# A change to a kernel

A Trainium2 kernel in raw Bass. Each change is traced through the code before it is run; then its result is given, and at the end why.

## The inputs

From the reference program:

~~~python
D_MODEL = 1024
BATCH = 1
SEQ = 1024
DEPTH = 2
CHUNK = 64
HEAD_DIM = 64
N_MIXERS = 2
SWA_Q_HEADS = 16
SWA_KV_HEADS = 4
SWA_WINDOW = 128
SWA_WIN_CHUNKS = SWA_WINDOW // CHUNK
FOX_HEADS = 16
FOX_QBLOCK = 128
D_FF = -(-8 * D_MODEL // (3 * 256)) * 256
ROPE_THETA = 10000.0
RMS_EPS = 1e-6
NEG_INF = -1e30
N_A_LAYERS = (DEPTH + 1) // 2
N_B_LAYERS = DEPTH // 2
kernel_name = "hybrid_swa_sink_fox_trunk"
_drawn_inputs = setup_inputs
def setup_inputs(seed: int = 0) -> dict:
    key = jax.random.key(seed)
    ks = jax.random.split(key, 16)
    f32 = jnp.float32
    D = D_MODEL
    swa_in_w = (SWA_Q_HEADS + 2 * SWA_KV_HEADS) * HEAD_DIM
    fox_in_w = 3 * FOX_HEADS * HEAD_DIM + FOX_HEADS
    x = jax.random.normal(ks[0], (BATCH, SEQ, D), f32)
    norm_mix = 1.0 + 0.05 * jax.random.normal(ks[1], (DEPTH, D), f32)
    norm_ffn = 1.0 + 0.05 * jax.random.normal(ks[2], (DEPTH, D), f32)
    swa_w_in = jax.random.normal(ks[3], (N_A_LAYERS, D, swa_in_w), f32) * D ** -0.5
    swa_sinks = jax.random.normal(ks[4], (N_A_LAYERS, SWA_Q_HEADS), f32)
    swa_w_out = jax.random.normal(ks[5], (N_A_LAYERS, SWA_Q_HEADS * HEAD_DIM, D), f32) * (SWA_Q_HEADS * HEAD_DIM) ** -0.5
    fox_w_in = jax.random.normal(ks[6], (N_B_LAYERS, D, fox_in_w), f32) * D ** -0.5
    fox_f_bias = (jnp.linspace(1.0, 6.0, FOX_HEADS, dtype=f32)[None, :]
                  + 0.1 * jax.random.normal(ks[7], (N_B_LAYERS, FOX_HEADS), f32))
    fox_w_out = jax.random.normal(ks[8], (N_B_LAYERS, FOX_HEADS * HEAD_DIM, D), f32) * (FOX_HEADS * HEAD_DIM) ** -0.5
    ffn_w_gate_up = jax.random.normal(ks[9], (DEPTH, D, 2 * D_FF), f32) * D ** -0.5
    ffn_w_down = jax.random.normal(ks[10], (DEPTH, D_FF, D), f32) * D_FF ** -0.5
    norm_final = 1.0 + 0.05 * jax.random.normal(ks[11], (D,), f32)
    return {"x": x, "norm_mix": norm_mix, "norm_ffn": norm_ffn,
            "swa_w_in": swa_w_in, "swa_sinks": swa_sinks, "swa_w_out": swa_w_out,
            "fox_w_in": fox_w_in, "fox_f_bias": fox_f_bias, "fox_w_out": fox_w_out,
            "ffn_w_gate_up": ffn_w_gate_up, "ffn_w_down": ffn_w_down,
            "norm_final": norm_final}
def setup_inputs(seed=0):
    import zlib
    import numpy as np
    out = dict(_drawn_inputs(seed))
    spreads = {}
    factors = {'swa_sinks': 8.0}
    for name, (base, spread) in spreads.items():
        noise = np.random.default_rng([zlib.crc32(name.encode()), seed]).standard_normal(out[name].shape)
        drawn = base * np.exp(spread * noise) if base else spread * noise
        out[name] = __import__('jax').numpy.asarray(drawn.astype(out[name].dtype))
    for name, factor in factors.items():
        out[name] = (out[name] * factor).astype(out[name].dtype)
    return out
~~~

## The kernel

This version passes the check below. Parts that the changes do not touch are left out, as marked.

~~~python
import numpy as np
from contextlib import ExitStack
import concourse.bass as bass
from concourse import mybir
FP32 = mybir.dt.float32
F32R = mybir.dt.float32r
BF16 = mybir.dt.bfloat16
ALU = mybir.AluOpType
ACT = mybir.ActivationFunctionType
AX = mybir.AxisListType
P = 128
SEQ = 1024
D = 1024
KD = D // P
TT = SEQ // P
HALF = SEQ // 2
# ... lines 17 to 20 left out
FOX_H = 16
# ... lines 22 to 26 left out
FOX_IN = 3 * FOX_H * HD // P
# ... lines 28 to 30 left out
def trunk(nc, x, norm_mix, norm_ffn, swa_w_in, swa_sinks, swa_w_out, fox_w_in, fox_f_bias, fox_w_out,
          w_gate_up, w_down, norm_final, rope, masks, out):
    ctx = ExitStack()
    with ctx:
        base = (nc.sbuf_base + 63) // 64 * 64
        def at(name, kib, shape, dt=FP32):
            return nc.alloc_sbuf_tensor_at(name, shape, dt, offset=base + int(kib * 1024))
# ... lines 38 to 42 left out
        h_hi = at("h_hi", 32, [P, KD, SEQ], F32R)
        h_lo = at("h_lo", 64, [P, KD, SEQ], F32R)
# ... lines 45 to 59 left out
        o_hi = [at(f"o_hi{h}", (172, 140)[h], [P, KD, HALF], F32R) for h in range(2)]
        o_lo = [at(f"o_lo{h}", (188, 156)[h], [P, KD, HALF], F32R) for h in range(2)]
# ... lines 62 to 66 left out
        gate = [at(f"gate{i}", 140 + 4 * i, [FOX_H, SEQ]) for i in range(8)]
# ... lines 68 to 71 left out
        rstd_lin = at("rstd", 176, [P, SEQ])
        ssq_start = at("ssq_start", 196, [P, SEQ])
        ssq_lin = at("ssq_lin", 112, [P, SEQ])
        ssq_ffn = at("ssq_ffn", 120, [P, SEQ])
        work_a = at("work_a", 152, [P, SEQ])
        work_b = at("work_b", 156, [P, SEQ])
        work_c = at("work_c", 180, [P, SEQ])
        start_h = [at(f"start_h{i}", 168 + 4 * i, [P, KD, P]) for i in range(2)]
# ... lines 80 to 86 stand in the diff
        a_sum = [at(f"a_sum{i}", 48 + 2 * i, [P, KH, P]) for i in range(4)]
        a_hi = [at(f"a_hi{i}", 56 + 4 * i, [P, KH, P], F32R) for i in range(7)]
        a_lo = [at(f"a_lo{i}", 58 + 4 * i, [P, KH, P], F32R) for i in range(7)]
        p1_keep = at("p1_keep", 84, [P, HALF])
        p5_keep = at("p5_keep", 86, [P, HALF])
        p57_keep = at("p57_keep", 88, [P, HALF])
        u2_keep = at("u2_keep", 90, [P, HALF])
# ... lines 94 to 97 left out
        b_hi = [at(f"b_hi{i}", B_AT[i], [P, KH, HALF], F32R) for i in range(7)]
        b_lo = [at(f"b_lo{i}", B_LO[i], [P, KH, HALF], F32R) for i in range(7)]
        b_full = [None, None] + [at(f"b_full{i}", 100 if i == 2 else B_LO[i], [P, KH, HALF]) for i in range(2, 7)]
        n00, n10, n01 = [at(f"n{w}", k0, [P, KH, HALF]) for w, k0 in (("00", 124), ("10", 132), ("01", 92))]
# ... lines 102 to 122 left out
        f_bias = small("f_bias", [FOX_H, 1])
# ... lines 124 to 126 left out
        neg_max = [small(f"neg_max{i}", [P, GQ]) for i in range(6)]
        psum_l = [small(f"psum_l{i}", [P, GQ]) for i in range(6)]
        sink_e = [small(f"sink_e{i}", [P, GQ]) for i in range(4)]
        inv_l = [small(f"inv_l{i}", [P, GQ]) for i in range(6)]
        eps_c = small("eps_c", [P, 1])
# ... lines 132 to 140 stand in the diff
        bank = [psum[:, i * HALF:(i + 1) * HALF] for i in range(8)]
        x_scr = nc.dram_tensor("x_scr", [P, KD, SEQ], FP32).ap()
        swa_qk = [nc.dram_tensor(f"swa_qk_{w}", [(SWA_Q + SWA_KV) * HD, SEQ], FP32).ap() for w in ("hi", "lo")]
        swa_v = [nc.dram_tensor(f"swa_v_{w}", [SWA_KV // 2 * P, TT, P], FP32).ap() for w in ("hi", "lo")]
        fox_qk = [nc.dram_tensor(f"fox_qk_{w}", [2 * FOX_H * HD, SEQ], FP32).ap() for w in ("hi", "lo")]
        fox_v = [nc.dram_tensor(f"fox_v_{w}", [FOX_H // 2 * P, TT, P], FP32).ap() for w in ("hi", "lo")]
        hid_scr = nc.dram_tensor("hid_scr", [P, FT, SEQ], FP32).ap()
        cum_scr = nc.dram_tensor("cum_scr", [FOX_H, SEQ], FP32).ap()
# ... lines 149 to 188 left out
        gate_w = sem("gate_w")
        gate_mm = sem("gate_mm")
        gate_v = sem("gate_v")
# ... lines 192 to 239 left out
        def norm_cols(part):
            t = norm_tiles(part)
            return slice(t[0], t[-1] + 1)
        def prod_at(r, i):
            return (prod_a, 2 * r + i + 1) if i < 2 else (prod_b, 5 * r + i - 1)
        def prod_bank(q, i):
            return bank[4 * q + P_BANK[i]]
# ... lines 247 to 257 left out
        def out_bank(t):
            b = (0, 2, 6)[t % 3]
            return psum[:, b * HALF:b * HALF + D]
        def half(h):
            return slice(h * HALF, (h + 1) * HALF)
# ... lines 263 to 265 left out
        class Attention:
            def __init__(self, name):
                self.name, self.fox = name, name == "fox"
                self.units = FOX_H if self.fox else SWA_KV
# ... lines 270 to 305 left out
            def bank_of(self, u, e, s, j):
# ... lines 307 to 309 left out
                return bank[self.turns[f % n]], ago
# ... lines 311 to 314 left out
        T_BANKS = (4, 5, 7)
        O_BANK = 6
        swa, fox = Attention("swa"), Attention("fox")
        cum_in = [sem(f"fox_cum_in{e}") for e in range(2)]
        fox_moved = sem("fox_moved")
        fox_joined = sem("fox_joined")
# ... lines 321 to 327 stand in the diff
            return None if last else (2 * pi + 2, 0, i - 2 * a.steps)
        def a_done(a, pi, i, first):
            if i < 0:
                return None
            if i == 0:
                return None if first else (2 * pi - 1, 1, a.steps - 1, pi - 1)
# ... lines 334 to 337 left out
        def rows(e):
            return slice(e * HD, (e + 1) * HD)
        def fox_w(t):
            return (t + 1) * P
        def fox_at(t):
            return {1: P, 3: HALF}.get(t, 0)
# ... lines 344 to 365 left out
        def _(sp):
# ... lines 367 to 379 left out
            def load_qk(a, u, e):
                hi, lo = a.qk
                wait(sp, a.qk_done, a.steps * (u - 1))
                if a.fox:
                    q_hi, q_lo, k = fox_operands(u, e)[:3]
                    for r in range(2):
                        sp.dma_start(q_hi[rows(r), :].bitcast(FP32), hi[bass.ds(u * HD, HD), :]).then_inc(a.qk_in[e], 16)
                        sp.dma_start(k[rows(r), :].bitcast(FP32), a.qk[r][bass.ds((FOX_H + u) * HD, HD), :])\
                            .then_inc(a.qk_in[e], 16)
                        sp.dma_start(q_lo[rows(r), :].bitcast(FP32), lo[bass.ds(u * HD, HD), :]).then_inc(a.qk_in[e], 16)
                    wait(sp, a.max_done, a.steps * (u - 1))
                    sp.dma_start(cum_all[e][:, :], cum_scr[bass.ds(u, 1), :].to_broadcast([P, SEQ])).then_inc(cum_in[e], 16)
                    return
                load_q(a, u, e)
                load_k(a, u, e)
# ... lines 395 to 399 left out
            def load_k(a, u, e):
                at0 = slice((SWA_Q + u) * HD, (SWA_Q + u + 1) * HD)
# ... lines 402 to 404 left out
            def load_v(a, u, e, pi):
                wait(sp, a.pv_done, a.groups * (u - 1))
                if a.fox:
                    for r in range(2):
                        sp.dma_start(fox_operands(u, e)[3][:, :, rows(r)].bitcast(FP32),
                                     a.v[r][bass.ds(pi * P, P), :, rows(e)])\
                            .then_inc(a.v_in[e], 16)
                    return
                for src, dst in zip(a.v, (v_hi, v_lo)):
                    for r in range(2):
                        sp.dma_start(dst[e][:, :, rows(r)].bitcast(FP32), src[u // 2 * P:(u // 2 + 1) * P, :, rows(u % 2)])\
                            .then_inc(a.v_in[e], 16)
            def load_unit(a, u, e, pi):
                load_qk(a, u, e)
                load_v(a, u, e, pi)
# ... lines 420 to 479 left out
            def attention_loads(a):
                if a.fox:
                    sp.wait_ge(gate_stored, 16)
                    sp.wait_ge(stored[0], 16 * SWA_IN + 32 * (FOX_H + 2) // 2)
                    load_unit(a, 0, 0, 0)
                else:
# ... lines 486 to 496 stand in the diff
                            load_unit(a, 2 * pi + e, e, pi)
                else:
                    for u in range(2, a.units):
                        load_unit(a, u, u % 2, u // 2)
                k = 2 if a.fox else 0
# ... lines 502 to 535 left out
            f0 = 3 * FOX_H * HD
            sp.dma_start(wf_raw[:, :, :], w_in_view["fox"][:, :, f0:f0 + FOX_H]).then_inc(gate_in, 16)
# ... lines 538 to 552 left out
        def _(pool):
            nc.gpsimd.memset(ones[:, :], 1.0).then_inc(ones_ready, 1)
            def norm_probs(a, u, e, s):
# ... lines 556 to 558 left out
                if a.fox:
                    for i, t in enumerate(a.tiles[s]):
                        sc = score[sl][:, fox_at(t):fox_at(t) + fox_w(t)]
                        last = nc.gpsimd.tensor_tensor(sc, sc, inv_l[sl][:, i:i + 1].to_broadcast([P, fox_w(t)]),
                                                       ALU.mult)
                    last.then_inc(a.norm_done, 1)
                else:
                    w0 = 0 if s else P
                    sc = score[sl][:, :].rearrange("p (g w) -> p g w", g=GQ)[:, :, w0:]
                    nc.gpsimd.tensor_tensor(sc, sc, inv_l[sl][:, :].unsqueeze(2).to_broadcast([P, GQ, 2 * P - w0]),
                                            ALU.mult).then_inc(a.norm_done, 1)
# ... lines 570 to 581 left out
            def weight_sums(r, q):
# ... lines 583 to 585 left out
                for n, (dst, in0, in1, op) in enumerate(((0, a10, a11, ALU.add), (1, a00, a10, ALU.subtract),
                                                         (2, a_sum[0][:, :, :], a00, ALU.subtract),
                                                         (3, a01, a_sum[2][:, :, :], ALU.subtract))):
                    wait(pool, a_low, NP * (r - 1) + 3 + n)
                    wait(pool, a_summed, 4 * r + n)
                    nc.gpsimd.tensor_tensor(a_sum[dst][:, :, :], in0, in1, op).then_inc(a_summed, 1)
# ... lines 592 to 596 left out
            def sum_squares_out(g):
                used = SQ_USED[g]
                for j in range(2 * KD):
# ... lines 600 to 604 left out
                    if m == 0:
                        nc.gpsimd.tensor_copy(ssq_ffn[:, half(h)], sq_ffn[j % 2][:, :]).then_inc(sq_used, 1)
                    else:
                        nc.gpsimd.tensor_tensor(ssq_ffn[:, half(h)], ssq_ffn[:, half(h)], sq_ffn[j % 2][:, :], ALU.add)\
                            .then_inc(sq_used, 1)
                    used += 1
            def sum_squares(g):
                def pair(i, first):
                    for p in range(2):
                        for h in range(2):
# ... lines 615 to 617 left out
                            if first and p == 0:
                                nc.gpsimd.tensor_copy(ssq_lin[:, half(h)], sq_lin[h][:, :]).then_inc(sq_used, 1)
                            else:
                                nc.gpsimd.tensor_tensor(ssq_lin[:, half(h)], ssq_lin[:, half(h)], sq_lin[h][:, :], ALU.add)\
# ... lines 622 to 625 left out
            def rope_cosine(c):
                pool.wait_ge(evac_done, 2 * c + 2)
                wait(pool, c_ready, c)
                nc.gpsimd.tensor_tensor(rope_part[:, :], work_a[:, :], rope_cos[:, :], ALU.mult).then_inc(cos_done, 1)
            for t in range(TT):
                pool.wait_ge(start_copy, t + 1)
                xs = x_t[:, :, t * P:(t + 1) * P]
                nc.gpsimd.tensor_tensor(start_sq[:, :, t * P:(t + 1) * P], xs, xs, ALU.mult).then_inc(start_square, 1)
# ... lines 634 to 648 left out
        def _(act):
            def high(c, p):
                act.wait_ge(w_loaded[p], 8 * (c - p) + 16)
                wait(act, mm_done, 2 * c - 2)
                nc.scalar.activation(w_hi[p][:, :, :], w_raw[p][:, :, :], ACT.Copy).then_inc(w_high, 1)
            def d_high(c, p):
                act.wait_ge(w_loaded[p], 8 * (c - p) + 16)
                wait(act, mm_done, 2 * c - 2)
                nc.scalar.activation(dw_hi[p][:, :, :], dw_raw[p][:, :, :], ACT.Copy).then_inc(w_high, 1)
# ... lines 658 to 662 left out
            def norm_spread(k, part=None):
                rstd = rstd_ffn if k % 2 else rstd_lin
                for h in range(2) if part is None else (part,):
                    act.wait_ge(bc_done, 2 * k + h + 1)
                    nc.scalar.activation(rstd[:, half(h)], bank[6 + h], ACT.Copy).then_inc(rstd_ready, 1)
            def part_high_of(p, before, scale, s, value):
                act.wait_ge(s, value)
                wait(act, stored[p], 16 * (before - p))
                nc.scalar.activation(part_hi[p][:, :], work_c[:, :], ACT.Copy, scale=scale).then_inc(part_high, 1)
            def value_high_of(p, before, t_before):
                act.wait_ge(stored[p], 16 * (before - p))
                for h in range(2):
                    act.wait_ge(part_t, 2 * t_before + h + 1)
                    nc.scalar.activation(part_hi[p][:, half(h)], bank[4 + h], ACT.Copy).then_inc(value_high, 1)
# ... lines 677 to 703 left out
            def probs_high(a, u, e, s):
# ... lines 705 to 707 left out
                for j, blocks in enumerate(a.blocks[s]):
# ... lines 709 to 715 left out
                    else:
                        nc.scalar.activation(swa_p_hi[par][:, blocks, :], tb, ACT.Copy).then_inc(a.ph_done, 1)
            def result_high(a, u, e, s, pi):
                g = a.group(s)
                pb = bank[O_BANK]
                if a.fox:
                    act.wait_ge(fox_joined, a.groups * u + g + 1)
                    apart(act)
                    nc.scalar.activation(o_hi[g // 2][rows(e), bass.ds(pi, 1), g % 2 * 2 * P:(g % 2 + 1) * 2 * P],
                                         joint[g % 2][rows(e), :].unsqueeze(1), ACT.Copy).then_inc(a.oh_done, 1)
# ... lines 726 to 764 left out
            def update_out(c0, g, layer):
                k, r0 = g + 1, FT * layer
                for j in range(2 * KD):
# ... lines 768 to 775 left out
                    nc.scalar.activation(sq_ffn[j % 2][:, :], x_t[:, m, half(h)], ACT.Square).then_inc(sq_done, 1)
# ... lines 777 to 788 left out
            def update_ffn(c0, k, c_next=None):
                def pair(i, ahead):
                    for p in range(2):
                        c, m = c0 + 2 * i + p, 2 * i + p
                        for h in range(2):
                            act.wait_ge(evac_done, 2 * c + h + 1)
                            apart(act)
                            dst = (h_hi if c_next else x_fin)[:, bass.ds(m, 1), half(h)]
# ... lines 797 to 808 left out
            def weight_high(r, q, i):
# ... lines 810 to 814 left out
                nc.scalar.activation(a_hi[i][:, :, :], a_block(q, i), ACT.Copy).then_inc(a_high, 1)
            def block_high(layer, i):
# ... lines 817 to 821 left out
                nc.scalar.activation(b_hi[i][:, :, :], src[:, :, :], ACT.Copy).then_inc(b_high, 1)
            def set_high_of(dst, src):
                nc.scalar.activation(dst, src, ACT.Copy).then_inc(set_high, 1)
# ... lines 825 to 829 left out
            def products_act(r, q, first=False, last=False, layer=0, c0=0):
# ... lines 831 to 833 left out
                nc.scalar.activation(p1_keep[:, :], bk(0), ACT.Copy).then_inc(p1_kept, 1)
# ... lines 835 to 838 left out
                nc.scalar.activation(gate_out[q][:, half(0)], gate_out[q][:, half(0)], ACT.Silu).then_inc(silu_done, 1)
                act.wait_ge(*prod_at(r, 2))
                wait(act, p57_kept, r)
                nc.scalar.activation(p5_keep[:, :], bk(2), ACT.Copy).then_inc(p5_kept, 1)
# ... lines 843 to 851 left out
                nc.scalar.activation(u2_keep[:, :], bk(4), ACT.Copy).then_inc(u2_kept, 1)
# ... lines 853 to 858 left out
                nc.scalar.activation(gate_out[q][:, half(1)], gate_out[q][:, half(1)], ACT.Silu).then_inc(silu_done, 1)
# ... lines 860 to 899 left out
            def start_high(t):
                act.wait_ge(start_gain, t + 1)
                nc.scalar.activation(h_hi[:, :, t * P:(t + 1) * P], start_h[t % 2][:, :, :], ACT.Copy)\
                    .then_inc(start_hi, 1)
            for t in range(TT):
                ps = psum[:, t % 2 * D:(t % 2 + 1) * D].rearrange("p (k q) -> p k q", q=P)
                act.wait_ge(xin_t, t + 1)
                nc.scalar.activation(x_t[:, :, t * P:(t + 1) * P], ps, ACT.Copy).then_inc(start_copy, 1)
# ... lines 908 to 936 left out
            act.wait_ge(x_stored, 16)
            attention(swa)
            update_out(C_O0, 0, 0)
            ffn(0, C_F0, 1)
            update_ffn(C_F0 + 2 * KD, 1, C_A1)
# ... lines 942 to 948 stand in the diff
                    c = C_A1 + m
                    high(c + 2, p)
                    if not (first and p == 0):
# ... lines 952 to 960 stand in the diff
            act.wait_ge(gate_v, GATE_STEPS)
            act.dma_start(cum_scr[:, :], gate[7][:, :]).then_inc(gate_stored, 16)
            with act.Fori(4, 8) as i:
                fox_in_pair(i, 1.0)
            def value_pair(i, first=False):
# ... lines 966 to 977 left out
            store_value(1, SWA_IN + FOX_IN - 1, fox_v, FOX_H // 2 - 1)
# ... lines 979 to 985 left out
            for t in range(1, TT, 2):
                act.wait_ge(out_t, t + 1)
                nc.scalar.activation(out_tile[t][:, :], out_bank(t), ACT.Copy, scale=nat_y[:, t:t + 1])\
# ... lines 989 to 992 left out
        def _(dve):
            V = nc.vector
            def low(c, p):
                dve.wait_ge(w_high, c + 1)
                V.tensor_tensor(w_lo[p][:, :, :], w_raw[p][:, :, :], w_hi[p][:, :, :].bitcast(FP32), ALU.subtract)\
                    .then_inc(w_split, 1)
            def d_low(c, p):
                dve.wait_ge(w_high, c + 1)
                V.tensor_tensor(dw_lo[p][:, :, :], dw_raw[p][:, :, :], dw_hi[p][:, :, :].bitcast(FP32), ALU.subtract)\
# ... lines 1002 to 1007 left out
            def norm_factor(k, part=None):
# ... lines 1009 to 1011 left out
                step(V.tensor_scalar(v, bank[5][:, c], 1.0 / D, EPS, ALU.mult, ALU.add))
                step(V.reciprocal(y, y))
                step(V.tensor_tensor(t, y, y, ALU.mult))
                step(V.tensor_tensor(t, t, v, ALU.mult))
                step(V.tensor_scalar(t, t, -0.5, 1.5, ALU.mult, ALU.add))
                step(V.tensor_tensor(y, y, t, ALU.mult))
                assert newton_at[0] == NEWTON_STEPS * (seq + 1)
            def norm_diag(k, part=None):
# ... lines 1020 to 1022 left out
                V.tensor_tensor(diag[:, c, :], ident[:, :].unsqueeze(1).to_broadcast([P, n, P]),
                                nat_y[:, c].unsqueeze(2).to_broadcast([P, n, P]), ALU.mult).then_inc(diag_done, 1)
            def scale_half(c, h, dst, src):
                dve.wait_ge(mm_done, 2 * c + h + 1)
                V.tensor_tensor(dst[:, half(h)], src, rstd_lin[:, half(h)], ALU.mult).then_inc(evac_done, 1)
            def part_low_of(p, n, scale):
                dve.wait_ge(part_high, n + 1)
                V.scalar_tensor_tensor(out=part_lo[p][:, :], in0=work_c[:, :], scalar=scale,
                                       in1=part_hi[p][:, :].bitcast(FP32), op0=ALU.mult, op1=ALU.subtract)\
                    .then_inc(part_low, 1)
            def value_strip(c, p, before, t_before):
                dve.wait_ge(part_low, before)
                for h in range(2):
                    scale_half(c, h, work_c, bank[2 * p + h])
                low(c + 2, p)
                for h in range(2):
                    dve.wait_ge(value_high, 2 * t_before + h + 1)
                    last = V.tensor_tensor(part_lo[p][:, half(h)], bank[4 + h], part_hi[p][:, half(h)].bitcast(FP32),
                                           ALU.subtract)
                last.then_inc(part_low, 1)
            def scores(a, u, e, s):
                n = a.count(u, s)
                sl = a.ring(e, s)
                ps = psum[:, s % 2 * SEQ:(s % 2 + 1) * SEQ]
                dve.wait_ge(a.qk_done, n + 1)
                if a.fox:
# ... lines 1049 to 1051 left out
                    for i, t in enumerate(a.tiles[s]):
                        here = slice(fox_at(t), fox_at(t) + fox_w(t))
                        last = V.tensor_tensor_reduce(out=score[sl][:, here], in0=ps[:, here],
                                                      in1=cum_all[e][:, 0:fox_w(t)],
                                                      scale=SCALE, scalar=3.0e38, op0=ALU.add, op1=ALU.min,
# ... lines 1057 to 1063 left out
                V.scalar_tensor_tensor(out=neg_max[sl][:, :], in0=neg_max[sl][:, :], scalar=SCALE,
                                       in1=sinks[:, GQ * u:GQ * (u + 1)], op0=ALU.mult, op1=ALU.min).then_inc(swa_row, 1)
                dve.wait_ge(swa_row, 2 * (n + 1))
                V.tensor_tensor(sink_e[sl][:, :], neg_max[sl][:, :], sinks[:, GQ * u:GQ * (u + 1)], ALU.subtract)\
                    .then_inc(a.max_done, 1)
            def inverse(a, u, e, s):
# ... lines 1070 to 1075 left out
                else:
                    V.tensor_tensor(psum_l[sl][:, :], psum_l[sl][:, :], sink_e[sl][:, :], ALU.add)\
# ... lines 1078 to 1080 left out
            def probs_low(a, u, e, s):
                par = a.group(s) % 2
                for j, blocks in enumerate(a.blocks[s]):
# ... lines 1084 to 1086 left out
                    if a.fox:
                        for (dst, src), (high_part, _) in zip(fox_pieces(blocks, tb, fox_p_lo[par]),
                                                              fox_pieces(blocks, tb, fox_p_hi[par])):
                            last = V.tensor_tensor(dst, src, high_part.bitcast(FP32), ALU.subtract)
                        last.then_inc(a.t_free, 1)
                    else:
                        V.tensor_tensor(swa_p_lo[par][:, blocks, :], tb, swa_p_hi[par][:, blocks, :].bitcast(FP32),
                                        ALU.subtract).then_inc(a.t_free, 1)
            def result_low(a, u, e, s, pi):
# ... lines 1096 to 1098 left out
                if a.fox:
                    at0 = (rows(e), bass.ds(pi, 1), slice(g % 2 * 2 * P, (g % 2 + 1) * 2 * P))
                    V.tensor_tensor(o_lo[g // 2][at0], joint[g % 2][rows(e), :].unsqueeze(1), o_hi[g // 2][at0].bitcast(FP32),
                                    ALU.subtract).then_inc(a.o_free, 1)
# ... lines 1103 to 1109 left out
            def join(a, u, e, s, pi):
# ... lines 1111 to 1113 left out
                V.tensor_tensor(joint[g % 2][rows(e), :], bank[O_BANK][rows(0), 0:2 * P], v_low_part[g % 2][rows(0), :],
                                ALU.add).then_inc(fox_joined, 1)
# ... lines 1116 to 1144 left out
            def add_strip(c, m, p):
                for h in range(2):
                    dve.wait_ge(mm_done, 2 * c + h + 1)
                    xs = x_t[:, bass.ds(m, 1), half(h)]
                    V.tensor_tensor(xs, bank[2 * p + h].unsqueeze(1), xs, ALU.add).then_inc(evac_done, 1)
            def update_out(c0, layer, back, k):
                for j in range(2 * KD):
# ... lines 1152 to 1157 left out
                    V.tensor_tensor(x_t[:, m, half(h)], bank[j % 4], x_t[:, m, half(h)], ALU.add).then_inc(evac_done, 2)
# ... lines 1159 to 1173 left out
            def update_ffn(c0, c_next=None):
                def low_part(k):
                    for h in range(2):
                        dve.wait_ge(hi_done, 2 * k + h + 1)
                        V.scalar_tensor_tensor(out=h_lo[:, k, half(h)], in0=x_t[:, k, half(h)],
                                               scalar=gains[:, 2, k:k + 1], in1=h_hi[:, k, half(h)].bitcast(FP32),
                                               op0=ALU.mult, op1=ALU.subtract).then_inc(h_ready, 1)
# ... lines 1181 to 1203 left out
            def blocks_dve(layer, k):
                n0, t0 = 4 * layer, 4 * layer
                def mixed(dst, in0, in1):
                    V.tensor_tensor(dst[:, :, :], in0[:, :, :], in1[:, :, :], ALU.subtract).then_inc(t_dve, 1)
# ... lines 1208 to 1223 left out
            def set_low_of(dst, src, high_part):
                V.tensor_tensor(dst, src, high_part.bitcast(FP32), ALU.subtract).then_inc(set_low, 1)
# ... lines 1226 to 1229 left out
            def products_dve(r, j, q, first=False, last=False, layer=0, c0=0):
# ... lines 1231 to 1238 left out
                V.tensor_tensor(gate_h[0], bk(1), p1_keep[:, :], ALU.add).then_inc(c_done, 1)
# ... lines 1240 to 1246 left out
                V.tensor_tensor(p57_keep[:, :], bk(3), p5_keep[:, :], ALU.add).then_inc(p57_kept, 1)
# ... lines 1248 to 1255 left out
                V.tensor_tensor(hid_h[1], u2_keep[:, :], p57_keep[:, :], ALU.add).then_inc(c_done, 1)
# ... lines 1257 to 1261 left out
                V.tensor_tensor(gate_h[1], bk(5), u2_keep[:, :], ALU.add).then_inc(c_done, 1)
# ... lines 1263 to 1266 left out
                V.tensor_tensor(hid_h[1], hid_h[1], gate_h[1], ALU.mult).then_inc(hid_done, 1)
# ... lines 1268 to 1270 left out
                V.tensor_tensor(hid_h[0], bk(6), u2_keep[:, :], ALU.add).then_inc(c_done, 1)
# ... lines 1272 to 1274 left out
                V.tensor_tensor(hid_h[0], hid_h[0], gate_h[0], ALU.mult).then_inc(hid_done, 1)
                if last:
                    d_low(c0 + 1, 1)
            def ffn(layer, c0, k, stored_x):
# ... lines 1279 to 1292 left out
                for gi in range(2):
                    behind = 2 if gi == 0 else 0
                    for m in range(KD):
                        if gi == 0 and m % 2 == 0:
                            dve.wait_ge(x_ffn[m // 2], 16 * (layer + 1))
                        if m >= behind:
                            dve.wait_ge(set_high, FT * layer + done + m - behind + 1)
                            at0 = (slice(None), m - behind, slice(None))
# ... lines 1301 to 1305 left out
            def start_low(t):
                dve.wait_ge(start_hi, t + 1)
                V.tensor_tensor(h_lo[:, :, t * P:(t + 1) * P], start_h[t % 2][:, :, :],
                                h_hi[:, :, t * P:(t + 1) * P].bitcast(FP32), ALU.subtract).then_inc(h_ready, 1)
            dve.wait_ge(gain_in, 16)
            for t in range(TT):
                dve.wait_ge(start_copy, t + 1)
                wait(dve, h_ready, t - 1)
                V.tensor_tensor(start_h[t % 2][:, :, :], x_t[:, :, t * P:(t + 1) * P],
                                gains[:, 0, :].unsqueeze(2).to_broadcast([P, KD, P]), ALU.mult).then_inc(start_gain, 1)
# ... lines 1316 to 1321 left out
            for t in range(TT):
                dve.wait_ge(start_square, t + 1)
                V.tensor_reduce(ssq_start[:, t * P:(t + 1) * P], start_sq[:, :, t * P:(t + 1) * P].rearrange("p k q -> p q k"),
                                AX.X, ALU.add).then_inc(start_sum, 1)
# ... lines 1326 to 1329 left out
            V.tensor_scalar(sinks[:, :], sinks[:, :], -1.0, None, ALU.mult).then_inc(const_ready, 1)
            norm_diag(0)
            dve.wait_ge(rstd_ready, 2)
            def swa_rope_strip(c, p, first=False, before=-1.0):
                if not first:
                    dve.wait_ge(c_ready, c)
                scale_half(c, 0, work_a, bank[2 * p])
                if not first:
                    part_low_of(1 - p, c - 1, before)
                scale_half(c, 1, work_a, bank[2 * p + 1])
# ... lines 1340 to 1347 left out
                V.tensor_tensor(work_b[:, :], work_b[:, :], rope_sin[:, :], ALU.mult).then_inc(sin_done, 1)
# ... lines 1349 to 1352 left out
                V.tensor_tensor(work_c[:, :], rope_part[:, :], work_b[:, :], ALU.add).then_inc(c_ready, 1)
# ... lines 1354 to 1363 left out
                value_strip(10 + p, p, 10 + p, p)
            attention(swa)
            update_out(C_O0, 0, 0, 1)
            ffn(0, C_F0, 1, 16 * (KD + 1))
            update_ffn(C_F0 + 2 * KD, C_A1)
# ... lines 1369 to 1376 stand in the diff
                    scale_half(C_A1 + m, h, work_c, bank[2 * p + h])
                low(C_A1 + m + 2, p)
                part_low_of(p, SWA_IN - 2 + m, scale)
            fox_in_strip(0, 0)
            fox_in_strip(1, 1)
            G = [g[:, :] for g in gate]
            gate_at = [0]
            def gate_step(ins):
                gate_at[0] += 1
# ... lines 1386 to 1392 stand in the diff
            dve.wait_ge(gate_a, 1)
            gate_step(V.tensor_scalar(G[4], G[3], 1.0, None, ALU.add))
            gate_step(V.tensor_scalar(G[1], G[4], -1.0, None, ALU.add))
            gate_step(V.tensor_tensor(G[1], G[3], G[1], ALU.subtract))
            dve.wait_ge(gate_a, 2)
            fox_in_strip(2, 0)
            gate_step(V.reciprocal(G[6], G[4]))
            fox_in_strip(3, 1)
            gate_step(V.tensor_tensor(G[1], G[1], G[6], ALU.mult))
            gate_step(V.tensor_tensor(G[5], G[5], G[1], ALU.add))
            gate_step(V.tensor_scalar(G[0], G[0], 0.0, 1.0 / SCALE, ALU.min, ALU.mult))
            gate_step(V.scalar_tensor_tensor(out=G[5], in0=G[5], scalar=-1.0 / SCALE, in1=G[0],
                                             op0=ALU.mult, op1=ALU.add))
            gate_step(V.memset(G[2], 1.0))
            gate_step(V.tensor_tensor_scan(G[7], G[2], G[5], 0.0, ALU.mult, ALU.add))
            assert gate_at[0] == GATE_STEPS, gate_at
# ... lines 1409 to 1423 left out
            for t in range(0, TT, 2):
                dve.wait_ge(out_t, t + 1)
                V.tensor_scalar(out_tile[t][:, :], out_bank(t), nat_y[:, t:t + 1], None, ALU.mult)\
                    .then_inc(out_ready[0], 1)
        @block.tensor
        def _(pe):
            T = nc.tensor
            def chunk(c, p, n, mh, ml, ready=None, after=None, w=(w_hi, w_lo), order=None):
                whi, wlo = w[0][p], w[1][p]
                pe.wait_ge(w_split, c + 1)
                for h in range(2):
                    wait(pe, evac_done, 2 * c + h - 3)
                    for i, k in enumerate(order or range(n)):
                        if ready:
                            ready(h, i)
                        T.matmul(bank[2 * p + h], whi[:, k, :], mh[:, k, half(h)], start=i == 0, stop=False)
                        T.matmul(bank[2 * p + h], whi[:, k, :], ml[:, k, half(h)], start=False, stop=False)
                        last = T.matmul(bank[2 * p + h], wlo[:, k, :], mh[:, k, half(h)], start=False,
# ... lines 1442 to 1445 left out
            def norm_sums(k, part=None):
# ... lines 1447 to 1454 left out
                for t in norm_tiles(part):
                    last = T.matmul(bank[5][:, t:t + 1], ssq[:, t * P:(t + 1) * P], ones[:, 0:1], start=True,
                                    stop=part is None)
                    if part is not None:
                        last = T.matmul(bank[5][:, t:t + 1], sq_ffn[1][:, t % 4 * P:(t % 4 + 1) * P], ones[:, 0:1],
                                        start=False, stop=True)
                last.then_inc(nat_done, 1)
            def norm_bc(k, part=None):
                pe.wait_ge(diag_done, NORM_SEQ[k, part] + 1)
                diag = diag_ffn if k % 2 else diag_lin
                for h in range(2) if part is None else (part,):
                    T.matmul(bank[6 + h], ones[:, :], diag[:, 4 * h:4 * h + 4, :], start=True, stop=True)\
# ... lines 1467 to 1476 left out
            def values_t(c, before):
                pe.wait_ge(evac_done, 2 * c + 2)
                for h in range(2):
                    pe.wait_ge(part_low, before)
                    for b in range(4):
                        last = T.transpose(bank[4 + h][:, b * P:(b + 1) * P], work_c[:, (4 * h + b) * P:(4 * h + b + 1) * P],
                                           ident[:, :])
                    last.then_inc(part_t, 1)
            def value_chunks(c0, pairs, before):
                def pair(i, first):
                    for p in range(2):
# ... lines 1488 to 1492 left out
                        chunk(c, p, KD, h_hi, h_lo, None, after)
# ... lines 1494 to 1506 left out
            def qk(a, u, e, s):
# ... lines 1508 to 1512 left out
                if a.fox:
                    q_hi, q_lo, key = fox_operands(u, e)[:3]
                    for t in a.tiles[s]:
                        qs, w = slice(t * P, (t + 1) * P), fox_w(t)
                        for cc in range(0, w, HALF):
                            ww = min(HALF, w - cc)
                            ps = psum[:, at0 + fox_at(t) + cc:at0 + fox_at(t) + cc + ww]
                            diagonal = cc + ww == w
                            T.matmul(ps, q_hi[:, qs], key[:, cc:cc + ww], start=True, stop=False)
# ... lines 1522 to 1552 left out
            def pv(a, u, e, s, pi):
# ... lines 1554 to 1566 left out
                else:
                    terms = [(t - 1 + j, j, slice(0, HALF)) for j in range(0 if t else 1, 2)]
                    ph, pl, vh, vl = swa_p_hi[par], swa_p_lo[par], v_hi[e], v_lo[e]
                    for i, (vt, pt, cs) in enumerate(terms):
                        T.matmul(pb[:, cs], vh[:, vt, :], ph[:, pt, cs], start=i == 0, stop=False)
                        T.matmul(pb[:, cs], vh[:, vt, :], pl[:, pt, cs], start=False, stop=False)
                        last = T.matmul(pb[:, cs], vl[:, vt, :], ph[:, pt, cs], start=False,
                                        stop=i == len(terms) - 1)
                last.then_inc(a.pv_done, 1)
            def out_first(a, m, ks, begin):
                for k in ks:
                    T.matmul(bank[m], w_hi[m][:, k, :], o_hi[0][:, k, :], start=begin and k == 0, stop=False)
                    T.matmul(bank[m], w_hi[m][:, k, :], o_lo[0][:, k, :], start=False, stop=False)
                    last = T.matmul(bank[m], w_lo[m][:, k, :], o_hi[0][:, k, :], start=False, stop=k == KD - 1)
# ... lines 1581 to 1614 left out
            def out_projection(a, c0, k, layer):
# ... lines 1616 to 1620 left out
                for j in range(2, 2 * KD):
# ... lines 1622 to 1625 left out
                    for i in range(KD):
                        T.matmul(bank[j % 4], w_hi[p][:, i, :], o_hi[h][:, i, :], start=i == 0, stop=False)
                        T.matmul(bank[j % 4], w_hi[p][:, i, :], o_lo[h][:, i, :], start=False, stop=False)
                        last = T.matmul(bank[j % 4], w_lo[p][:, i, :], o_hi[h][:, i, :], start=False, stop=i == KD - 1)
# ... lines 1630 to 1634 left out
            def product(r, q, i, blocks=None):
# ... lines 1636 to 1645 left out
                for j in range(KH):
                    T.matmul(out_ps, a_hi[i][:, j, :], b_hi[i][:, j, :], start=not more and j == 0, stop=False,
                             skip_group_check=True)
                    T.matmul(out_ps, a_hi[i][:, j, :], b_lo[i][:, j, :], start=False, stop=False,
                             skip_group_check=True)
                    last = T.matmul(out_ps, a_lo[i][:, j, :], b_hi[i][:, j, :], start=False, stop=j == KH - 1,
# ... lines 1652 to 1684 left out
            for t in range(TT):
# ... lines 1686 to 1688 left out
                for k in range(KD):
                    at0 = t % 2 * D + k * P
                    last = T.transpose(psum[:, at0:at0 + P], start_x[t % 4][:, k * P:(k + 1) * P], ident[:, :])
# ... lines 1692 to 1695 left out
                    pe.wait_ge(h_ready, 4 * h + 4)
            linear(C_A0, KD, h_hi, h_lo, start_wait, norm=0)
            linear_rest(C_A0, 5, KD, h_hi, h_lo)
            value_chunks(C_A0 + 10, 1, SWA_IN - 2)
            attention(swa)
# ... lines 1701 to 1713 stand in the diff
            attention(fox)
            out_projection(fox, C_O1, 3, 1)
            ffn(1, C_F1, 3)
            pe.wait_ge(hi_done, 32)
            pe.wait_ge(evac_done, 2 * C_END)
            for t in range(TT):
# ... lines 1720 to 1723 left out
                for k in range(KD):
                    last = T.transpose(out_bank(t)[:, k * P:(k + 1) * P], x_fin[:, k, t * P:(t + 1) * P], ident[:, :])
# ... lines 1726 to 1759 left out
~~~

## The check

Each version is built for the chip and then run in the instruction-level simulator with its race detector on. The run must end, and the outputs must be finite and agree with the reference within bounds. A version can fail by a data race, a semaphore race, a deadlock, NaN or inf, wrong values, a read of memory that it has not written, or a refusal by the build. The simulator fills memory that was never written with NaN and refuses most reads of bytes that still belong to an earlier tile.

## Change 1, to the kernel above

~~~diff
--- before.py
+++ after.py
@@ -80,7 +80,7 @@
         diag_lin = at("diag", 172, [P, TT, P])
         sq_lin = [at(f"sq_lin{i}", 108 + 2 * i, [P, HALF]) for i in range(2)]
         sq_ffn = [at(f"sq_ffn{i}", 92 + 2 * i, [P, HALF]) for i in range(2)]
-        cum_all = [at(f"cum_all{i}", 136 - 4 * i, [P, SEQ]) for i in range(2)]
+        cum_all = [at(f"cum_all{i}", (136, 60)[i], [P, SEQ]) for i in range(2)]
         gate_out = [at(f"gate_out{i}", 4 * i, [P, SEQ]) for i in range(2)]
         hid_out = [at(f"hid_out{i}", 8 + 4 * i, [P, SEQ]) for i in range(2)]
         a_raw = [at(f"a_raw{i}", 32 + 8 * i, [P, 2, KD, P]) for i in range(2)]
@@ -132,9 +132,9 @@
         warm = small("warm", [P, 1])
         part_hi = [at(f"part_hi{i}", 120 + 4 * i, [P, SEQ], F32R) for i in range(2)]
         part_lo = [at(f"part_lo{i}", 128 + 4 * i, [P, SEQ], F32R) for i in range(2)]
-        wf_lo = at("wf_lo", 184, [P, KD, FOX_H], F32R)
-        wf_raw = at("wf_raw", 185, [P, KD, FOX_H])
-        wf_hi = at("wf_hi", 186, [P, KD, FOX_H], F32R)
+        wf_raw = at("wf_raw", 184, [P, KD, FOX_H])
+        wf_both = at("wf_both", 184 + 0.5, [P, KD, 3 * FOX_H], F32R)
+        wf_hi, wf_lo = wf_both[:, :, 0:FOX_H], wf_both[:, :, 2 * FOX_H:3 * FOX_H]
         causal = at("causal", 192, [P, P])
         band = at("band", 193, [P, 2 * P])
         psum = nc.alloc_psum_tensor("psum", [P, 8 * HALF], FP32)
@@ -321,7 +321,7 @@
         swa_row = sem("swa_row")
         N_CONST = 7
         NEWTON_STEPS = 6
-        GATE_STEPS = 14
+        GATE_STEPS = 16
         def a_step(a, pi, i, last):
             if i < 2 * a.steps:
                 return 2 * pi + i // a.steps, i // a.steps, i % a.steps
@@ -486,11 +486,15 @@
                     sp.wait_ge(stored[0], 16 * (SWA_Q // 2 + 2))
                     load_k(a, 0, 0)
                 sp.wait_ge(mm_done, 2 * (C_O1 if a.fox else C_O0))
+                if a.fox:
+                    load_qk(a, 1, 1)
                 for p in range(2):
                     sp.wait_ge(stored[p], 16 * (SWA_IN + (FOX_IN if a.fox else 0)))
                 if not a.fox:
                     load_v(a, 0, 0, 0)
-                load_unit(a, 1, 1, 0)
+                if not a.fox:
+                    load_qk(a, 1, 1)
+                load_v(a, 1, 1, 0)
                 if a.fox:
                     with sp.Fori(1, a.units // 2) as pi:
                         for e in range(2):
@@ -942,7 +946,7 @@
             norm_root(2)
             norm_spread(2)
             act.wait_ge(gate_in, 32)
-            nc.scalar.activation(wf_hi[:, :, :], wf_raw[:, :, :], ACT.Copy).then_inc(gate_w, 1)
+            nc.scalar.activation(wf_hi, wf_raw[:, :, :], ACT.Copy).then_inc(gate_w, 1)
             def fox_in_pair(i, scale, first=False):
                 for p in range(2):
                     m = 2 * i + p
@@ -952,9 +956,9 @@
                         store_part(1 - p, SWA_IN + m - 1, fox_qk, m - 1)
                     part_high_of(p, SWA_IN + m, scale, evac_done, 2 * c + 2)
             fox_in_pair(0, -1.0, True)
-            act.wait_ge(gate_v, 4)
+            act.wait_ge(gate_v, 6)
             nc.scalar.activation(gate[3][:, :], gate[2][:, :], ACT.Exp).then_inc(gate_a, 1)
-            act.wait_ge(gate_v, 5)
+            act.wait_ge(gate_v, 7)
             nc.scalar.activation(gate[5][:, :], gate[4][:, :], ACT.Ln).then_inc(gate_a, 1)
             with act.Fori(1, 4) as i:
                 fox_in_pair(i, -1.0)
@@ -1369,8 +1373,8 @@
             norm_diag(2)
             dve.wait_ge(rstd_ready, 6)
             dve.wait_ge(gate_w, 1)
-            V.tensor_tensor(wf_lo[:, :, :], wf_raw[:, :, :], wf_hi[:, :, :].bitcast(FP32), ALU.subtract)\
-                .then_inc(gate_w, 1)
+            V.memset(wf_both[:, :, FOX_H:2 * FOX_H].bitcast(FP32), 0.0).then_inc(gate_w, 1)
+            V.tensor_tensor(wf_lo, wf_raw[:, :, :], wf_hi.bitcast(FP32), ALU.subtract).then_inc(gate_w, 1)
             def fox_in_strip(m, p, scale=-1.0):
                 dve.wait_ge(part_low, SWA_IN + m)
                 for h in range(2):
@@ -1386,7 +1390,10 @@
                 ins.then_inc(gate_v, 1)
                 dve.wait_ge(gate_v, gate_at[0])
             dve.wait_ge(gate_mm, 1)
-            gate_step(V.tensor_tensor(G[0], psum[0:FOX_H, 4 * HALF:6 * HALF], rstd_lin[0:FOX_H, :], ALU.mult))
+            low_rows = slice(2 * FOX_H, 3 * FOX_H)
+            gate_step(V.tensor_copy(G[0], psum[low_rows, 4 * HALF:6 * HALF]))
+            gate_step(V.tensor_tensor(G[0], psum[0:FOX_H, 4 * HALF:6 * HALF], G[0], ALU.add))
+            gate_step(V.tensor_tensor(G[0], G[0], rstd_lin[0:FOX_H, :], ALU.mult))
             gate_step(V.tensor_scalar(G[0], G[0], f_bias[:, :], None, ALU.add))
             gate_step(V.tensor_scalar(G[1], G[0], -1.0, None, ALU.mult))
             gate_step(V.tensor_tensor(G[2], G[0], G[1], ALU.min))
@@ -1701,13 +1708,12 @@
             out_projection(swa, C_O0, 1, 0)
             ffn(0, C_F0, 1)
             linear(C_A1, KD, h_hi, h_lo, h_wait(TT), norm=2, w=(dw_hi, dw_lo))
-            pe.wait_ge(gate_w, 2)
+            pe.wait_ge(gate_w, 3)
             for h in range(2):
                 for k in range(KD):
-                    dst = bank[4 + h][0:FOX_H, :]
-                    T.matmul(dst, wf_hi[:, k, :], h_hi[:, k, half(h)], start=k == 0, stop=False)
-                    T.matmul(dst, wf_hi[:, k, :], h_lo[:, k, half(h)], start=False, stop=False)
-                    last = T.matmul(dst, wf_lo[:, k, :], h_hi[:, k, half(h)], start=False, stop=k == KD - 1)
+                    dst = bank[4 + h][0:3 * FOX_H, :]
+                    T.matmul(dst, wf_both[:, k, :], h_hi[:, k, half(h)], start=k == 0, stop=False)
+                    last = T.matmul(dst, wf_both[:, k, :], h_lo[:, k, half(h)], start=False, stop=k == KD - 1)
             last.then_inc(gate_mm, 1)
             linear_rest(C_A1, 8, KD, h_hi, h_lo)
             value_chunks(C_A1 + 16, 4, SWA_IN + 16)
~~~

### Trace

1. The hunks, in order.
- `cum_all[1]` moves from 132 KiB to 60 KiB; `cum_all[0]` stays at 136.
- `wf_raw` moves to 184. `wf_both` [P, 8, 48] sits at 184.5; `wf_hi` is columns 0:16 and `wf_lo` columns 32:48.
- `GATE_STEPS` goes from 14 to 16.
- SP issues `load_qk(fox, 1, 1)` before the final `stored` waits; the V load stays after them.
- ACT writes `wf_hi` under its new form, and its `gate_v` waits become 6 and 7.
- DVE adds a memset of columns 16:32, so `gate_w` reaches 3.
- The first gate step on DVE becomes a copy, an add and a multiply over banks 4 and 5.
- PE waits for `gate_w` 3 and runs two matmuls per k into 48 partitions.

2. `cum_all[1]`, bytes. It is 1024 fp32, or 4 KiB, so 60..64. `h_hi` is 8*1024*4 = 32 KiB at 32..64, so the new tile lies exactly on `h_hi[:, 7, :]`. Could the DMA land while PE still reads k = 7? The load is issued after `sp.wait_ge(mm_done, 2 * (C_O1 ...))`. `mm_done` rises twice per chunk, and chunks below C_O1 include all 24 strips of the second input projection. The gate matmuls precede `linear_rest` on PE, and the Trainium skill says in its tensor engine page that matmuls start and complete in program order. So every reader of `h_hi` is finished at that count. DVE reads of `h_hi` in `low_part` fed `h_ready` earlier still. Closed.

3. The other owners of 60..64. `a_hi[1]` is at 60..62 and `a_lo[1]` at 62..64, both FFN tiles. For layer 0 they die before `h_hi` is rewritten for layer 1. For layer 1 ACT reaches `weight_high` after its attention, where `result_high` waits for `fox_joined`, which follows the PV of the last step and therefore its scores. The places of the fox operands and score rings are in left-out lines, so whether one of them holds 60..64 cannot be checked.

4. The early `load_qk(fox, 1, 1)`, source side. Does DRAM hold head 1? Query rows 64..127 are in strip 0 and key rows (16+1)*64 = 1088..1151 in strip 8, both of parity 0. SP has already waited `stored[0]` at 16*12 + 32*18//2 = 192 + 288 = 480. At 32 per even strip that is 15 strips: 6 SWA and 9 fox, m = 0, 2, ..., 16. Strips 0 and 8 are inside. Could a later strip's partial increments stand in for an earlier one? `part_high_of` waits for the full earlier count of its parity before it rewrites `part_hi[p]`, so stores of one parity do not run ahead. `cum_scr` is covered by `gate_stored` 16.

5. The early load, destination side. `part_lo[1]` is at 132..136, still being read by the last stores at this point. The old `cum_all[1]` lay exactly there; the new one does not, so that overlap is gone. `part_hi` and `part_lo` span 120..136. Do `q_hi`, `q_lo` and `k` of e = 1 fall there? `fox_operands` is left out, so this stays unchecked. In `load_qk`, the waits for u = 1 have values steps*0 = 0, so nothing new can block. `load_v(a, 1, 1, 0)` still follows both `stored` waits.

6. The SWA branch. The order is `load_v(0)`, then `load_qk(1)`, then `load_v(1)`; `load_unit` was `load_qk` plus `load_v`. It is the same sequence. For fox, six operand DMAs on `qk_in[1]` and one on `cum_in[1]` keep their counts. No deadlock follows, since `mm_done` 2*C_O1 was already waited on before.

7. `wf_both`, bytes. 8*48*4 = 1536, so 184.5..186.0; `wf_raw` is 8*16*4 = 512 at 184..184.5. `work_c` ends at 184 and `o_lo[0]` starts at 188. The old trio spanned 184..186.5. The printed tiles do not overlap the new pair.

8. Who writes each column before PE reads? Columns 0:16 come from ACT (`gate_w` 1). DVE waits for 1, memsets 16:32 (2), then writes 32:48 (3). PE waits for 3, and three increments exist in all, so all three writers are needed. The subtraction reads `wf_raw` and `wf_hi` only, neither touched by the memset. The `bitcast(FP32)` view into an F32R tile is the form already used for loaded operands such as `q_hi`.

9. Gate matmuls. The stationary operand is 48 columns and contiguous, the moving one is 512, and the output is `bank[4 + h][0:48, :]`, 2 KiB in one bank. At k = 0 the first matmul has start=True; per the Trainium skill's PSUM page that clears quadrants 0 and 1 of the bank, the ones written. For k = 7 the last has stop=True. Rows 0:16 hold hi*(h_hi+h_lo), rows 16:32 zeros, rows 32:48 lo*(h_hi+h_lo). Their sum is the old three terms plus lo*lo, which is closer to exact. Bank 5 earlier held the norm sums; DVE's `norm_factor` read them in `norm_diag(2)`, and both precede the DVE increments that PE waits for.

10. Reading it back. The copy takes PSUM partitions 32..47 and writes G[0] partitions 0..15. Is a shift of start partition legal? `join` writes `rows(e)` from `rows(0)`, so offset 64 from 0 is an accepted form, and 32 is a quadrant start. The add has one PSUM input and one SBUF input, inside the one-PSUM-input limit. The multiply takes G[0] and `rstd_lin[0:16]`, both starting in quadrant 0. Each `gate_step` waits for its own count, so the in-place chain has no stale read. The next PE writes to banks 4 and 5 are the value transposes, which need `evac_done` of value strips that DVE evacuates after the whole gate chain.

11. Counts. Copy, add, mult, bias, negate and min are 6, so Exp of G[2] waits for 6. The G[4] add is 7, so Ln waits for 7. Then come G[1], G[1], reciprocal, mult, add, scalar, stt, memset and scan: 16. The assert holds, and ACT's store of `gate[7]` waits for 16, after the scan.

12. Weighing. No printed fault remains. The riskiest new access is the `cum_all[1]` DMA onto `h_hi[:, 7, :]`, closed by `sp.wait_ge(mm_done, 2 * (C_O1 ...))`. The residual risk is the unseen placement of the e = 1 operands against 120..136, or of attention tiles at 60..64, which would be a race. The forecast is a pass.

Verdict before the run: it passes the check (chance of passing: 82 in 100).

### Result

The version passed the check. It also gave the right result on a Trainium2 chip.

## Why change 1 passed

A near version failed with a data race:

~~~text
RaceCondition: Single-core race (core 0)
WRITE(cum_all1_144) without proper synchronization with prior op READ(part_lo1_247) that updates stored1 to 544, but this WRITE only waited on stored1 >= 512. Both are SDMA packets (numbered per (queue, engine) ring, over the whole run, in the order their producers registered them): prior is packets on HWDGE queue of Activation (qActDynamicHW) engines 0,1,2,3,4,5,6,7,8,9,10,11,12,13,14,15 (#93 on engine 0); current is packets on HWDGE queue of SP (qSPDynamicHW) engines 0,1,2,3,4,5,6,7,8,9,10,11,12,13,14,15 (#231 on engine 0): different DMA queues, and nothing but a waited semaphore orders pack [cut]
[cut]
~~~

From that version to this one:

~~~diff
--- before.py
+++ after.py
@@ -81,5 +81,5 @@
         sq_lin = [at(f"sq_lin{i}", 108 + 2 * i, [P, HALF]) for i in range(2)]
         sq_ffn = [at(f"sq_ffn{i}", 92 + 2 * i, [P, HALF]) for i in range(2)]
-        cum_all = [at(f"cum_all{i}", 136 - 4 * i, [P, SEQ]) for i in range(2)]
+        cum_all = [at(f"cum_all{i}", (136, 60)[i], [P, SEQ]) for i in range(2)]
         gate_out = [at(f"gate_out{i}", 4 * i, [P, SEQ]) for i in range(2)]
         hid_out = [at(f"hid_out{i}", 8 + 4 * i, [P, SEQ]) for i in range(2)]
~~~

The easiest place to break is the early `load_qk(a, 1, 1)`. It now runs after `mm_done` reaches `2 * C_O1`, but before the waits for `stored[p]` at 16 * (12 + 24) = 576. `mm_done` says the input matmuls are finished. It does not cover ACT's last stores to DRAM, which may still be reading `part_hi` and `part_lo`.

The near version kept `cum_all[1]` at 136 - 4 = 132 KiB. Those are the same 4 KiB as `part_lo[1]`, at 128 + 4. The message names this pair: WRITE(cum_all1) against READ(part_lo1), the read that brings `stored1` to 544, while the write was ordered only after 512. At 32 per strip, 544 is the 17th odd strip, fox m = 21. The DMAs sit on different queues, and by the message only a waited semaphore orders them. The skill page on DMA likewise names the completion semaphore as the ordering.

`(136, 60)[i]` removes the overlap. The bytes 60 to 64 KiB are `h_hi[:, 7, :]`, whose last readers are the input projection matmuls. `sp.wait_ge(mm_done, 2 * (C_O1 if a.fox else C_O0))` covers those. The deciding rule comes from the code's addresses together with the message: a load hoisted above the final `stored` waits may use only bytes that `mm_done` and the other waits still in front of it free.

The trace in hindsight. The forecast was right. Steps 2 and 5 decided it: the new address is freed by `mm_done`, and the old one was still `part_lo[1]` under store.

Step 7 is false where it says "The printed tiles do not overlap the new pair". `o_hi[0]` starts at 172 and holds 8 * 512 * 4 bytes, 16 KiB, so it spans 172 to 188 and contains 184 to 186. The old trio, 184 to 186.5, lay inside it too, so reuse in time keeps them apart.

Steps 3 and 5 left the attention tiles at 60 to 64 and the e = 1 operands against 120 to 136 open, because `fox_operands` and the score placement are left out. The passing run reported no race there.

To carry over. When a load is moved above a wait, list every buffer the load writes and check that the waits still in front of it cover the last reader of those bytes, stores to DRAM included. Matmul completion does not cover a DMA that is still reading a staging tile.
